# A change to a kernel

A Trainium2 kernel in raw Bass. Each change is traced through the code before it is run; then its result is given, and at the end why.

## The inputs

From the reference program:

~~~python
D_MODEL = 1024
BATCH = 1
SEQ = 256
DEPTH = 2
N_HEADS = 8
QK_NOPE_DIM = 128
QK_ROPE_DIM = 64
QK_DIM = QK_NOPE_DIM + QK_ROPE_DIM
V_HEAD_DIM = 128
Q_LORA_RANK = 384
KV_LORA_RANK = 256
ROPE_THETA = 10000.0
Q_BLOCK = 128
POOL_WINDOWS = (2, 4, 8, 16)
N_POOL_GROUPS = 4
POOL_GROUP_DIM = 128
POOL_DIM = N_POOL_GROUPS * POOL_GROUP_DIM
N_BRANCHES = 2
IN_DIM = POOL_DIM + Q_LORA_RANK + KV_LORA_RANK + QK_ROPE_DIM + N_BRANCHES * D_MODEL
SPLIT_POINTS = (POOL_DIM,
                POOL_DIM + Q_LORA_RANK,
                POOL_DIM + Q_LORA_RANK + KV_LORA_RANK,
                POOL_DIM + Q_LORA_RANK + KV_LORA_RANK + QK_ROPE_DIM)
D_FF = 2816
NORM_EPS = 1e-6
kernel_name = "macaron_gated_pool_mla_trunk"
_drawn_inputs = setup_inputs
def setup_inputs(seed: int = 0) -> dict:
    key = jax.random.key(seed)
    ks = jax.random.split(key, 24)
    f32 = jnp.float32
    def w(k, shape, fan_in):
        return jax.random.normal(k, shape, f32) * (fan_in ** -0.5)
    def gain(k, shape):
        return 1.0 + 0.02 * jax.random.normal(k, shape, f32)
    L, D = DEPTH, D_MODEL
    offsets = jax.random.randint(ks[1], (BATCH, 1), 0, 4096, dtype=jnp.int32)
    positions = offsets + jnp.arange(SEQ, dtype=jnp.int32)[None, :]
    return {
        "x": jax.random.normal(ks[0], (BATCH, SEQ, D), f32),
        "positions": positions,
        "norm_ffn1": gain(ks[2], (L, D)),
        "ffn1_up": w(ks[3], (L, D, 2 * D_FF), D),
        "ffn1_down": w(ks[4], (L, D_FF, D), D_FF),
        "norm_mix": gain(ks[5], (L, D)),
        "w_in": w(ks[6], (L, D, IN_DIM), D),
        "b_gate": 0.02 * jax.random.normal(ks[7], (L, N_BRANCHES * D), f32),
        "pool_maps": w(ks[8], (L, N_POOL_GROUPS, POOL_GROUP_DIM, POOL_GROUP_DIM), POOL_GROUP_DIM),
        "pool_scale": 1.0 + 0.1 * jax.random.normal(ks[9], (L, POOL_DIM), f32),
        "w_pool_proj": w(ks[10], (L, POOL_DIM, D), POOL_DIM),
        "q_latent_norm": gain(ks[11], (L, Q_LORA_RANK)),
        "w_uq": w(ks[12], (L, Q_LORA_RANK, N_HEADS * QK_DIM), Q_LORA_RANK),
        "kv_latent_norm": gain(ks[13], (L, KV_LORA_RANK)),
        "w_ukv": w(ks[14], (L, KV_LORA_RANK, N_HEADS * (QK_NOPE_DIM + V_HEAD_DIM)), KV_LORA_RANK),
        "w_attn_proj": w(ks[15], (L, N_HEADS * V_HEAD_DIM, D), N_HEADS * V_HEAD_DIM),
        "w_out": w(ks[16], (L, D, D), D),
        "norm_ffn2": gain(ks[17], (L, D)),
        "ffn2_up": w(ks[18], (L, D, 2 * D_FF), D),
        "ffn2_down": w(ks[19], (L, D_FF, D), D_FF),
        "final_norm": gain(ks[20], (D,)),
    }
def setup_inputs(seed=0):
    import zlib
    import numpy as np
    out = dict(_drawn_inputs(seed))
    spreads = {}
    factors = {'norm_ffn1': 4.667,
     'norm_mix': 4.07,
     'b_gate': 8.0,
     'q_latent_norm': 8.0,
     'kv_latent_norm': 8.0,
     'norm_ffn2': 5.67,
     'final_norm': 2.956}
    for name, (base, spread) in spreads.items():
        noise = np.random.default_rng([zlib.crc32(name.encode()), seed]).standard_normal(out[name].shape)
        drawn = base * np.exp(spread * noise) if base else spread * noise
        out[name] = __import__('jax').numpy.asarray(drawn.astype(out[name].dtype))
    for name, factor in factors.items():
        out[name] = (out[name] * factor).astype(out[name].dtype)
    return out
~~~

## The kernel

This version passes the check below. Parts that the changes do not touch are left out, as marked.

~~~python
import numpy as np
from contextlib import ExitStack
import concourse.bass as bass
from concourse import mybir
F32 = mybir.dt.float32
F32R = mybir.dt.float32r
I32 = mybir.dt.int32
ACT = mybir.ActivationFunctionType
ALU = mybir.AluOpType
AX = mybir.AxisListType
P = 128
S, D, DEPTH = 256, 1024, 2
TB = S // P
KD = D // P
HEADS, NOPE, ROPE, VD = 8, 128, 64, 128
QK = NOPE + ROPE
QR, KVR = 384, 256
WINDOWS = (2, 4, 8, 16)
PG = len(WINDOWS)
RAMP = max(WINDOWS)
POOL = PG * P
FF = 2816
EPS = 1e-6
THETA = 10000.0
SCALE = float(QK) ** -0.5
MASKED = -1e30
CH = 256
NCH = FF // CH
KCH = CH // P
GROUP = 2048
RING = 3
N512 = 512
PAIRS = HEADS // 2
C_POOL, C_Q, C_KV, C_GATE = 0, POOL, POOL + QR, POOL + QR + KVR + ROPE
KVW = KVR + ROPE
FFN_GROUPS = 3 * NCH
M_Q, M_KV, M_POOL, M_G0, M_G1, M_G2, M_MAPS, M_G3 = 0, 2, 4, 6, 8, 10, 12, 13
M_PAIR = 15
M_PP = M_PAIR + 2 * PAIRS
M_AP = M_PP + 2
M_WO = M_AP + 4
MIX_GROUPS = M_WO + 4
MIX0 = FFN_GROUPS
FFN2_0 = FFN_GROUPS + MIX_GROUPS
GROUPS = 2 * FFN_GROUPS + MIX_GROUPS
UPS = (NCH, 1, NCH - 1)
assert GROUPS % RING == 0 and FFN2_0 % RING == 0 and FFN_GROUPS % RING == 0
ROUND = 1.5 * 2.0 ** 23
TWO_PI = (6.28125, float(np.float32(0.0019350051879882812)), 3.0199159819344e-07)
PI_LOW = float(np.nextafter(np.float32(np.pi), np.float32(0)))
ROT_STEPS = 5 + TB + 2 * 8 + 6
QN, QRO, KN, VV = range(4)
PART_ORDER = [(p, part) for p in range(2) for part in (QN, QRO, KN, VV)]
PART_ORDER += [(2, QN), (2, QRO), (2, KN), (3, QN), (3, QRO), (2, VV), (3, KN), (3, VV)]
GU_BANK, TR_BANK = 4, 6
NORM_T_BANK = ((6, 7), (0, 2))
MERGE_T_BANK = ((6, 7), (3, 1))
def shape_constants():
# ... lines 59 to 61 left out
    window = np.zeros((S, PG, S), np.float32)
    inv_count = np.zeros((PG, S), np.float32)
    for g, w in enumerate(WINDOWS):
        inside = (t[:, None] <= t[None, :]) & (t[:, None] > t[None, :] - w)
        count = np.minimum(t + 1, w)
        window[:, g] = inside - np.eye(S) * count[None, :]
        inv_count[g] = np.float32(1.0) / count.astype(np.float32)
    window = np.concatenate([window[:P].reshape(P, -1), window[P:, :, P:].reshape(P, -1)], axis=1)
    half = ROPE // 2
# ... lines 71 to 73 left out
    freq_f = np.tile(freq, 4)[:, None] * np.ones((1, S), np.float32)
    phase_f = np.repeat([quarter, quarter, 0, 0], half)[:, None] * np.ones((1, S), np.float32)
    sign_f = np.repeat([1, 1, -1, 1], half)[:, None] * np.ones((1, S), np.float32)
    freq_t = np.tile(freq, 4 * TB)[None] * np.ones((P, 1), np.float32)
    phase_t = np.tile(np.repeat([quarter, quarter, 0, 0], half), TB)[None] * np.ones((P, 1), np.float32)
    sign_t = np.tile(np.repeat([1, 1, -1, 1], half), TB)[None] * np.ones((P, 1), np.float32)
    rotary = np.stack([np.concatenate([a, b], axis=1) for a, b in
                       ((freq_f, freq_t), (phase_f, phase_t), (sign_f, sign_t))], axis=1)
    return {
        "c_ident": ident, "c_causal": causal, "c_window": window.astype(np.float32),
        "c_inv_count": np.ascontiguousarray(inv_count[None, :, :RAMP]), "c_rotary": rotary.astype(np.float32),
    }
class Event:
    def __init__(self, sem, per_layer, first=0):
        self.sem, self.per_layer, self.first = sem, per_layer, first
    def upto(self, layer, n):
        return layer * self.per_layer + (n + self.first)
def trunk(nc, x_in, positions, gains, ffn1_up, ffn1_down, w_in, b_gate, pool_maps, pool_scale,
          w_pool_proj, q_latent_norm, w_uq, kv_latent_norm, w_ukv, w_attn_proj, w_out,
          ffn2_up, ffn2_down, c_ident, c_causal, c_window, c_inv_count, c_rotary, out):
    with ExitStack() as ctx:
        def sb(name, shape, dt=F32):
            return ctx.enter_context(nc.sbuf_tensor(name, shape, dt))
        def sem(name):
            return ctx.enter_context(nc.semaphore(name))
        def event(name, per_layer, first=0):
            return Event(sem(name), per_layer, first)
        x = sb("x", [P, TB, D])
        xs = sb("xs", [P, TB, D])
        raw = sb("raw", [P, RING, GROUP])
        w_hi = sb("w_hi", [P, RING, GROUP], F32R)
        w_lo = sb("w_lo", [P, RING, GROUP], F32R)
        xT = sb("xT", [P, 2, KD, S], F32R)
        pair1 = sb("pair1", [P, 2, KD, S], F32R)
# ... lines 108 to 116 left out
        causal_r = sb("causal_r", [P, P], F32R)
        inv_count = sb("inv_count", [P, PG, RAMP])
        gain = sb("gain", [P, D])
        lat_gain = sb("lat_gain", [P, QR + KVR])
        angle = sb("angle", [P, 2 * S])
        rot = sb("rot", [P, 2 * S])
        pscale = sb("pscale", [P, DEPTH, PG])
        stat = sb("stat", [P, 32])
        psum = ctx.enter_context(nc.psum_tensor("psum", [P, 8, N512], F32))
# ... lines 126 to 138 left out
        def pair(p, part):
            buf = (xT, pair1)[p % 2]
            return buf[:, :, 2 * part:2 * part + 2, :]
        NSQ, NMS, NRS = 0, 2, 4
        LSQ, LMS, LRS = 6, 10, 14
        SMX, SNM, SSUM, SINV = 18, 22, 26, 28
        stat2 = sb("stat2", [P, 2, 16])
        half_neg, neg_one = sb("half_neg", [P, 2]), sb("neg_one", [P, 4])
        table_junk = sb("table_junk", [P, 1])
        pos_col_i, pos_col = sb("pos_col_i", [P, TB], I32), sb("pos_col", [P, TB])
        rotary = gates[:, 0, 0:6 * S].rearrange("p (c n) -> p c n", c=3)
        freq, phase, sign = (rotary[:, i, :] for i in range(3))
        pos_row_i = gates[:, 0, 6 * S:7 * S].bitcast(I32)
        pos_row = gates[:, 0, 7 * S:8 * S]
        product = gates[:, 0, 6 * S:8 * S]
        turns = gates[:, 1, 0:2 * S]
        causal_f = turns[:, 0:P]
        window_f = gates[:, 1, 2 * S:8 * S]
        square_junk = scores[:, :, :].rearrange("p a n -> p (a n)")[:, 0:D]
        ROWS = (slice(0, S), slice(S, 2 * S), slice(2 * S, 2 * S + P), slice(2 * S + P, 3 * S))
        loads_begun = sem("loads_begun")
        raw_landed = [sem(f"raw_landed{i}") for i in range(RING)]
        x_landed = [sem(f"x_landed{t}") for t in range(TB)]
        ident_landed, gain0_landed = sem("ident_landed"), sem("gain0_landed")
        const_landed, out_landed = sem("const_landed"), sem("out_landed")
        gain_landed, latg_landed, bias_landed = sem("gain_landed"), sem("latg_landed"), sem("bias_landed")
        w_hi_done = event("w_hi_done", GROUPS)
        w_lo_done = event("w_lo_done", GROUPS, RING)
        w_used = event("w_used", GROUPS, RING)
        exponent_set, pos_landed = sem("exponent_set"), sem("pos_landed")
        out_rows = sem("out_rows")
        rot_step, rotary_ready = sem("rot_step"), event("rotary_ready", 1)
        QUARTERS = 2 * TB
# ... lines 172 to 209 left out
        def blk(t):
            return slice(t * P, (t + 1) * P)
        def flat(v, i):
            return v[:, i].rearrange("p a n -> p (a n)")
        def products(eng, L, ev, i, t, g):
            if t == 0:
                eng.wait_ge(ev.sem, ev.upto(L, i + 1))
            else:
                eng.wait_ge(w_used.sem, w_used.upto(L, g + 1))
        def quarter(s, h, t):
            return QUARTERS * (s - 1) + TB * h + t + 1
        def half(h):
            return slice(h * N512, (h + 1) * N512)
        def part_count(p, part):
            return PART_ORDER.index((p, part)) + 1
        def y_ready(eng, L, s, h, t):
            n = TB * h + t
            if s != 2:
                g = FFN_GROUPS if s == 1 else GROUPS
                if n == 3:
                    eng.wait_ge(w_used.sem, w_used.upto(L, g))
                else:
                    eng.wait_ge(y_done.sem, y_done.upto(L, (0 if s == 1 else 5) + n + 1))
            elif t == 0:
                eng.wait_ge(y_done.sem, y_done.upto(L, 3 + h + 1))
            else:
                eng.wait_ge(w_used.sem, w_used.upto(L, MIX0 + M_WO + 2 * h + 2))
        def tr_view(bank):
            return psum[:, bank, :].rearrange("p (k n) -> p k n", k=4)
        def hid_cols(j):
            return slice(KCH * S, 2 * KCH * S) if isinstance(j, int) and j == NCH - 1 else slice(0, KCH * S)
        def gu_group(f, j):
            return f * FFN2_0 + (1 if isinstance(j, int) and j == 0 else 3 * j)
        def part_products(eng, L, p, part):
            products(eng, L, part_done, 2 * p + part // 2, part % 2, MIX0 + M_PAIR + 2 * p + part // 2)
        def banks(b):
            return psum[:, b:b + 2, :].rearrange("p b n -> p (b n)")
        def mix_source(m, L):
            def rows(w, a, k, c0, n):
                return w[L, a * P:(a + k) * P, c0:c0 + n].rearrange("(k p) n -> p k n", p=P)
# ... lines 250 to 279 left out
            def dst(a, b):
                return lambda s: s[:, 0:3 * N512].rearrange("p (k h n) -> p k h n", k=3, n=P)[:, :, 2:4, a:b]
            def src(a, b):
                return lambda s: s[:, 0:6 * QK].rearrange("p (k h n) -> p k h n", k=3, h=2)[:, :, :, a:b]
# ... lines 284 to 290 left out
        def _(sp):
            def load(L, q, r, src, dst=None):
                if dst is None:
                    k, n = src.shape[1:]
                    dst = raw[:, r, 0:k * n].rearrange("p (k n) -> p k n", k=k)
                sp.wait_ge(w_lo_done.sem, w_lo_done.upto(L, RING * q + r + 1 - RING))
                sp.sem_inc(loads_begun, 1)
                sp.dma_start(dst, src).then_inc(raw_landed[r], 16)
            def load_up(L, f, q, r, j, a):
                src = ups[f][L, a * 4 * P:(a + 1) * 4 * P, :].rearrange("(k p) (u n) -> p k u n", p=P, u=2)
                dst = raw[:, r, :].rearrange("p (k u n) -> p k u n", k=4, u=2)
                load(L, q, r, src[:, :, 0, bass.ds(j * CH, CH)], dst[:, :, 0, :])
                sp.dma_start(dst[:, :, 1, :], src[:, :, 1, bass.ds(j * CH, CH)]).then_inc(raw_landed[r], 16)
            def load_down(L, f, q, r, j):
                load(L, q, r, downs[f][L, bass.ds(j * CH, CH), :].rearrange("(k p) n -> p k n", p=P))
            def ffn(L, f):
                q0 = f * FFN2_0 // RING
                load_up(L, f, q0, 0, 0, 0)
                load_up(L, f, q0, 1, 0, 1)
                with nc.sync.Fori(1, NCH) as j:
                    load_up(L, f, q0 + j - 1, 2, j, 0)
                    load_up(L, f, q0 + j, 0, j, 1)
                    load_down(L, f, q0 + j, 1, j - 1)
                load_down(L, f, q0 + NCH - 1, 2, NCH - 1)
            with nc.sync.Fori(0, DEPTH) as L:
                ffn(L, 0)
                for m in range(MIX_GROUPS):
                    load(L, (MIX0 + m) // RING, m % RING, mix_source(m, L))
                ffn(L, 1)
            out_v = out.rearrange("b (t p) d -> p (b t) d", p=P)
            for t in range(TB):
                sp.wait_ge(out_rows, t + 1)
                sp.dma_start(out_v[:, t], xs[:, t, :]).then_inc(out_landed, 16)
            sp.wait_ge(out_landed, 16 * TB)
        @block.gpsimd
        def _(pool):
            def broadcast(dst, src, landed):
                return pool.dma_start(dst, src.to_broadcast(list(dst.shape))).then_inc(landed, 16)
            pool.memset(half_neg[:, :], -0.5).then_inc(exponent_set, 1)
            pool.memset(neg_one[:, :], -1.0).then_inc(exponent_set, 1)
            pool.wait_ge(raw_landed[1], 32)
            pool.dma_start(rotary, c_rotary).then_inc(pos_landed, 16)
            pool.dma_start(pos_row_i, positions[0:1, :].to_broadcast([P, S])).then_inc(pos_landed, 16)
            with nc.allow_non_contiguous_dma(reason="256 positions"):
                pool.dma_start(pos_col_i[:, :], positions.rearrange("b (t p) -> p (b t)", p=P)).then_inc(pos_landed, 16)
            pool.dma_start(causal_f, c_causal).then_inc(const_landed, 16)
            pool.dma_start(window_f, c_window).then_inc(const_landed, 16)
            broadcast(inv_count[:, :], c_inv_count, const_landed)
            with nc.allow_non_contiguous_dma(reason="1024 scales"):
                pool.dma_start(pscale[:, :, :], pool_scale.rearrange("l (g p) -> p l g", p=P)).then_inc(const_landed, 16)
            def rsqrt(dst, src, width, done):
                return pool.tensor_tensor(dst, src, half_neg[:, 0:width], ALU.pow).then_inc(done.sem, 1)
            def norm_rsqrt(L, s):
                for t in range(TB):
                    pool.wait_ge(ms_done.sem, ms_done.upto(L, TB * s + t + 1))
                    rsqrt(stat[:, NRS + t:NRS + t + 1], stat[:, NMS + t:NMS + t + 1], 1, rstd_done)
            step = [0]
            def rot_op(ins):
                step[0] += 1
                ins.then_inc(rot_step, 1)
                pool.wait_ge(rot_step, step[0])
            def scalar(dst, a, c0, op0, c1=None, op1=None):
                if op1 is None:
                    rot_op(pool.tensor_scalar(dst, a, c0, None, op0))
                else:
                    rot_op(pool.tensor_scalar(dst, a, c0, c1, op0, op1))
            def tensor(dst, a, b, op):
                rot_op(pool.tensor_tensor(dst, a, b, op))
            def rotary_angles():
                pool.wait_ge(pos_landed, 16 * 3)
                rot_op(pool.tensor_copy(pos_row, pos_row_i))
                rot_op(pool.tensor_copy(pos_col[:, :], pos_col_i[:, :]))
                tensor(angle[:, 0:S], pos_row, freq[:, 0:S], ALU.mult)
                for t in range(TB):
                    cols = slice(S + t * P, S + (t + 1) * P)
                    tensor(angle[:, cols], freq[:, cols], pos_col[:, t:t + 1].to_broadcast([P, P]), ALU.mult)
                pool.wait_ge(const_landed, 16 * 4)
                pool.wait_ge(ident_landed, 16)
                rot_op(pool.tensor_copy(ident_r[:, :], ident[:, :]))
                rot_op(pool.tensor_copy(causal_r[:, :], causal_f))
                for unit in (1024.0, 1.0):
                    scalar(turns, angle[:, :], 1.0 / (2 * np.pi * unit), ALU.mult, ROUND, ALU.add)
                    scalar(turns, turns, -ROUND, ALU.add)
                    for c in TWO_PI:
                        scalar(product, turns, -c * unit, ALU.mult)
                        tensor(angle[:, :], product, angle[:, :], ALU.add)
                tensor(angle[:, :], angle[:, :], phase, ALU.add)
                scalar(turns, angle[:, :], PI_LOW, ALU.is_gt, -2 * np.pi, ALU.mult)
                tensor(angle[:, :], angle[:, :], turns, ALU.add)
                scalar(angle[:, :], angle[:, :], PI_LOW, ALU.min, -PI_LOW, ALU.max)
                tensor(angle[:, :], angle[:, :], sign, ALU.mult)
                rot_op(pool.tensor_copy(window[:, :], window_f))
            def normalise(L, p):
                row, st = scores[:, p % 2, :], stat2[:, p % 2, :]
                pool.wait_ge(exp_done.sem, exp_done.upto(L, p + 1))
                pool.tensor_tensor(st[:, 12:16], st[:, 8:12], neg_one[:, :], ALU.pow).then_inc(inv_done.sem, 1)
                pool.wait_ge(inv_done.sem, inv_done.upto(L, p + 1))
                for cols, i, n in ((slice(0, 2 * S), 12, S), (slice(2 * S, 3 * S), 14, P)):
                    v = row[:, cols].rearrange("p (h n) -> p h n", h=2)
                    last = pool.tensor_tensor(v, v, st[:, i:i + 2].unsqueeze(2).to_broadcast([P, 2, n]), ALU.mult)
                last.then_inc(prob_done.sem, 1)
            def next_gain(L, s):
                pool.wait_ge(normed.sem, normed.upto(L, quarter(s, 1, TB - 1)))
                broadcast(gain[:, :], gains[bass.ds(L * 3 + s + 1, 1), :], gain_landed)
            pool.wait_ge(exponent_set, 2)
            def opening(L):
                pool.wait_ge(w_hi_done.sem, w_hi_done.upto(L, 1))
                pool.tensor_tensor(w_lo[:, 0, :], raw[:, 0, :], w_hi[:, 0, :].bitcast(F32),
                                   ALU.subtract).then_inc(w_lo_done.sem, 1)
                norm_rsqrt(L, 0)
            def rest(L):
                broadcast(lat_gain[:, 0:QR], q_latent_norm[bass.ds(L, 1), :], latg_landed)
                broadcast(lat_gain[:, QR:QR + KVR], kv_latent_norm[bass.ds(L, 1), :], latg_landed)
                for t in range(TB):
                    broadcast(gates[:, t, :], b_gate[bass.ds(L, 1), :], bias_landed)
                next_gain(L, 0)
                next_gain(L, 1)
                norm_rsqrt(L, 1)
                for i in range(2):
                    pool.wait_ge(lat_ms.sem, lat_ms.upto(L, i + 1))
                    rs = stat[:, LRS + 2 * i:LRS + 2 * i + 2]
                    rsqrt(rs, stat[:, LMS + 2 * i:LMS + 2 * i + 2], 2, lat_rstd)
                    pool.wait_ge(lat_rstd.sem, lat_rstd.upto(L, i + 1))
                    pool.tensor_tensor(rs, rs, stat[:, NRS:NRS + TB], ALU.mult).then_inc(lat_scale.sem, 1)
                for p in range(PAIRS):
                    normalise(L, p)
                next_gain(L, 2)
                norm_rsqrt(L, 2)
            opening(0)
            rotary_angles()
            assert step[0] == ROT_STEPS, step[0]
            with nc.gpsimd.Fori(1, DEPTH) as L:
                rest(L - 1)
                opening(L)
            rest(DEPTH - 1)
            norm_rsqrt(DEPTH, 0)
        @block.scalar
        def _(act):
            def split(L, q, r, m=None, twos=0):
                per_layer = GROUPS // RING + 2 * UPS[r]
                act.wait_ge(raw_landed[r], (L * per_layer + q + 1 + twos) * 16)
                act.wait_ge(w_used.sem, w_used.upto(L, RING * q + r + 1 - RING))
                for dst, src in split_pieces(m):
                    last = act.activation(dst(w_hi[:, r, :]), src(raw[:, r, :]), ACT.Copy)
                last.then_inc(w_hi_done.sem, 1)
            def split_mix(L, m):
                if m < MIX_GROUPS:
                    split(L, (MIX0 + m) // RING, m % RING, m, UPS[m % RING])
                else:
                    r = m - MIX_GROUPS
                    split(L, FFN2_0 // RING, r, None, UPS[r] + 1)
            def high(L, after, n, dst, src, done):
                act.wait_ge(after.sem, after.upto(L, n))
                act.activation(dst, src, ACT.Copy).then_inc(done.sem, 1)
            def squares(L, s):
                for t in range(TB):
                    act.wait_ge(x_ready.sem, x_ready.upto(L, quarter(s, 1, t)))
                    if t:
                        act.wait_ge(sq_done.sem, sq_done.upto(L, TB * s + t))
                    act.activation(square_junk, x[:, t, :], ACT.Square,
                                   accum_out=stat[:, NSQ + t:NSQ + t + 1]).then_inc(sq_done.sem, 1)
            def norm(L, s, h):
                for t in range(TB):
                    high(L, norm_tr, quarter(s, h, t), xT[:, 0, 4 * h:4 * h + 4, blk(t)],
                         tr_view(NORM_T_BANK[h][t]), norm_hi)
            def rstd(t):
                return stat[:, NRS + t:NRS + t + 1]
            def silu(L, f, j):
                if isinstance(j, int) and j == 0:
                    act.wait_ge(rstd_done.sem, rstd_done.upto(L, 2 * TB * f + TB))
                for t in range(TB):
                    products(act, L, gu_done, f * NCH + j, t, gu_group(f, j))
                    act.activation(silu_sb[:, t, :], psum[:, GU_BANK + t, 0:CH], ACT.Silu,
                                   scale=rstd(t)).then_inc(silu_done.sem, 1)
            def hidden(L, f, j):
                high(L, hid_tr, f * NCH + j + 1, small_T[:, 0, hid_cols(j)], psum[:, TR_BANK, :], hid_hi)
            def ffn(L, f):
                q0 = f * FFN2_0 // RING
                u0, u2 = f * UPS[0], f * UPS[2]
                silu(L, f, 0)
                split(L, q0 + 1, 0, None, u0 + 2)
                with nc.scalar.Fori(1, NCH - 1) as j:
                    split(L, q0 + j, 1, None, (f + 1) * UPS[1])
                    hidden(L, f, j - 1)
                    split(L, q0 + j, 2, None, u2 + j + 1)
                    silu(L, f, j)
                    split(L, q0 + j + 1, 0, None, u0 + j + 2)
                j = NCH - 1
                split(L, q0 + j, 1, None, (f + 1) * UPS[1])
                hidden(L, f, j - 1)
                split(L, q0 + j, 2, None, u2 + UPS[2])
                silu(L, f, j)
                if f == 0:
                    split_mix(L, 0)
                hidden(L, f, j)
            def operands(L, p, which):
                for part in which:
                    src = psum[:, 2 + part, :]
                    if part == QRO:
                        high(L, rope_done, p + 1, flat(pair(p, part), 0), src, part_hi)
                        continue
                    if part == VV and p >= 2:
                        act.wait_ge(pv_done.sem, pv_done.upto(L, p - 1))
                    part_products(act, L, p, part)
                    act.activation(flat(pair(p, part), 0), src, ACT.Copy).then_inc(part_hi.sem, 1)
            def softmax(L, p):
                row = scores[:, p % 2, :]
                st = stat2[:, p % 2, :]
                act.wait_ge(bias_done.sem, bias_done.upto(L, p + 1))
                for i, (cols, bank) in enumerate(zip(ROWS, (6, 6, 7, 7))):
                    n = cols.stop - cols.start
                    src = psum[:, bank, (i % 2) * n:(i % 2 + 1) * n]
                    last = act.activation(row[:, cols], src, ACT.Exp, scale=SCALE,
                                          bias=st[:, 4 + i:5 + i], accum_out=st[:, 8 + i:9 + i])
                last.then_inc(exp_done.sem, 1)
            def probs(L, p):
                high(L, prob_tr, p + 1, small_T[:, 0, 0:3 * S], banks(0)[:, 0:3 * S], prob_hi)
            def heads_out(L, p):
                high(L, pv_done, p + 1, flat(oT[:, :, 2 * p:2 * p + 2, :], 0), psum[:, 0, :], o_hi)
            def gate(L, c):
                for t in range(TB):
                    g = gates[:, t, c * N512:(c + 1) * N512]
                    act.wait_ge(gate_biased.sem, gate_biased.upto(L, TB * c + t + 1))
                    act.activation(g, g, ACT.Sigmoid).then_inc(gate_sig.sem, 1)
            def latent_squares(L, i):
                done, m, bank, dst, n = ((q_done, M_Q, 4, qlat_s, QR), (kv_done, M_KV, 2, kvlat_s, KVR))[i]
                for t in range(TB):
                    products(act, L, done, 0, t, MIX0 + m + 1)
                    act.wait_ge(rstd_done.sem, rstd_done.upto(L, TB + t + 1))
                    c = LSQ + 2 * i + t
                    act.activation(dst[:, t, 0:n], psum[:, bank + t, 0:n], ACT.Square, scale=rstd(t),
                                   accum_out=stat[:, c:c + 1]).then_inc(lat_sq.sem, 1)
            def latent(L, i):
                for t in range(TB):
                    high(L, lat_tr, 2 * i + t + 1, latT[:, 0, 3 * i:3 * i + 3, blk(t)],
                         psum[:, (4, 2)[i] + t, 0:3 * P].rearrange("p (k n) -> p k n", k=3), lat_hi)
# ... lines 527 to 599 left out
            def merge_norm(L, h):
                for t in range(TB):
                    high(L, mrg_tr, TB * h + t + 1, xT[:, 0, 4 * h:4 * h + 4, blk(t)],
                         tr_view(MERGE_T_BANK[h][t]), mrg_hi)
            act.dma_start(ident[:, :], c_ident).then_inc(ident_landed, 16)
            act.dma_start(x[:, 0, :], x_in[0, blk(0), :]).then_inc(x_landed[0], 16)
            act.dma_start(gain[:, :], gains[0:1, :].to_broadcast([P, D])).then_inc(gain0_landed, 16)
            act.dma_start(x[:, 1, :], x_in[0, blk(1), :]).then_inc(x_landed[1], 16)
            act.wait_ge(exponent_set, 1)
            act.activation(table_junk[:, :], half_neg[:, 0:1], ACT.Silu)
            with nc.scalar.Fori(0, DEPTH) as L:
                split(L, 0, 0, None, 1)
                norm(L, 0, 0)
                split(L, 0, 1, None, 1)
                squares(L, 0)
                split(L, 0, 2, None, 1)
                norm(L, 0, 1)
                ffn(L, 0)
# ... lines 618 to 622 left out
                mixer(L)
                split(L, FFN2_0 // RING, 2, None, UPS[2] + 1)
                norm(L, 2, 1)
                squares(L, 2)
                ffn(L, 1)
            squares(DEPTH, 0)
        @block.vector
        def _(dve):
            def mul_add(dst, a, c, b):
                return dve.scalar_tensor_tensor(out=dst, in0=a, scalar=c, in1=b, op0=ALU.mult, op1=ALU.add)
            def times(dst, a, b):
                return dve.tensor_tensor(dst, a, b, ALU.mult)
            def minus(dst, a, b):
                return dve.tensor_tensor(dst, a, b, ALU.subtract)
            def split(L, q, r, m=None):
                dve.wait_ge(w_hi_done.sem, w_hi_done.upto(L, RING * q + r + 1))
                for dst, src in split_pieces(m):
                    last = minus(dst(w_lo[:, r, :]), src(raw[:, r, :]), dst(w_hi[:, r, :].bitcast(F32)))
                last.then_inc(w_lo_done.sem, 1)
            def split_mix(L, m):
                if m < MIX_GROUPS:
                    split(L, (MIX0 + m) // RING, m % RING, m)
                else:
                    split(L, FFN2_0 // RING, m - MIX_GROUPS)
            def low(L, high_done, n, dst, src, hi, done):
                dve.wait_ge(high_done.sem, high_done.upto(L, n))
                minus(dst, src, hi.bitcast(F32)).then_inc(done.sem, 1)
            def update(L, s, h, t):
                y_ready(dve, L, s, h, t)
                bank = 2 * t + h
                mul_add(x[:, t, half(h)], psum[:, bank, :], 1.0 if s == 2 else 0.5,
                        x[:, t, half(h)]).then_inc(x_ready.sem, 1)
                dve.wait_ge(x_ready.sem, x_ready.upto(L, quarter(s, h, t)))
                gained(L, s, h, t)
            def gained(L, s, h, t):
                times(xs[:, t, half(h)], x[:, t, half(h)], gain[:, half(h)]).then_inc(normed.sem, 1)
            def mean_squares(L, s):
                for t in range(TB):
                    dve.wait_ge(sq_done.sem, sq_done.upto(L, TB * s + t + 1))
                    dve.tensor_scalar(stat[:, NMS + t:NMS + t + 1], stat[:, NSQ + t:NSQ + t + 1], 1.0 / D, EPS,
                                      ALU.mult, ALU.add).then_inc(ms_done.sem, 1)
            def norm_low(L, s, h, t):
                low(L, norm_hi, quarter(s, h, t), xT[:, 1, 4 * h:4 * h + 4, blk(t)],
                    tr_view(NORM_T_BANK[h][t]), xT[:, 0, 4 * h:4 * h + 4, blk(t)], norm_lo)
            def rstd(t):
                return stat[:, NRS + t:NRS + t + 1]
# ... lines 669 to 681 left out
            def hidden_product(L, f, j):
                for t in range(TB):
                    n = (f * NCH + j) * TB + t + 1
                    dve.wait_ge(silu_done.sem, silu_done.upto(L, n))
                    dve.scalar_tensor_tensor(out=act_sb[:, t, :], in0=psum[:, GU_BANK + t, CH:2 * CH], scalar=rstd(t),
                                             in1=silu_sb[:, t, :], op0=ALU.mult, op1=ALU.mult).then_inc(act_done.sem, 1)
            def hidden(L, f, j):
                low(L, hid_hi, f * NCH + j + 1, small_T[:, 1, hid_cols(j)], psum[:, TR_BANK, :],
                    small_T[:, 0, hid_cols(j)], hid_lo)
            def ffn(L, f):
                q0 = f * FFN2_0 // RING
                hidden_product(L, f, 0)
                split(L, q0 + 1, 0)
                with nc.vector.Fori(1, NCH - 1) as j:
                    split(L, q0 + j, 1)
                    hidden(L, f, j - 1)
                    split(L, q0 + j, 2)
                    hidden_product(L, f, j)
                    split(L, q0 + j + 1, 0)
                j = NCH - 1
                split(L, q0 + j, 1)
                hidden(L, f, j - 1)
                split(L, q0 + j, 2)
                hidden_product(L, f, j)
                if f == 0:
                    split_mix(L, 0)
                hidden(L, f, j)
            def gate(L, c):
                for t in range(TB):
                    g = gates[:, t, c * N512:(c + 1) * N512]
                    dve.wait_ge(bias_landed, (L + 1) * 16 * TB)
                    products(dve, L, gate_done, c, t, MIX0 + (M_G0, M_G1, M_G2, M_G3)[c] + 1)
                    mul_add(g, psum[:, t, :], rstd(t), g).then_inc(gate_biased.sem, 1)
            def latent_norm(L, i):
                bank, dst, n, g0 = ((4, qlat_s, QR, 0), (2, kvlat_s, KVR, QR))[i]
                dve.wait_ge(lat_scale.sem, lat_scale.upto(L, i + 1))
                dve.wait_ge(latg_landed, (L + 1) * 32)
                for t in range(TB):
                    c = LRS + 2 * i + t
                    last = dve.scalar_tensor_tensor(out=dst[:, t, 0:n], in0=psum[:, bank + t, 0:n],
                                                    scalar=stat[:, c:c + 1], in1=lat_gain[:, g0:g0 + n],
                                                    op0=ALU.mult, op1=ALU.mult)
                last.then_inc(lat_normed.sem, 1)
            def latent_mean_squares(L, i):
                n = (QR, KVR)[i]
                dve.wait_ge(lat_sq.sem, lat_sq.upto(L, 2 * i + 2))
                dve.tensor_scalar(stat[:, LMS + 2 * i:LMS + 2 * i + 2], stat[:, LSQ + 2 * i:LSQ + 2 * i + 2],
                                  1.0 / n, EPS, ALU.mult, ALU.add).then_inc(lat_ms.sem, 1)
# ... lines 730 to 744 left out
            def latent(L, i):
                for t in range(TB):
                    low(L, lat_hi, 2 * i + t + 1, latT[:, 1, 3 * i:3 * i + 3, blk(t)],
                        psum[:, (4, 2)[i] + t, 0:3 * P].rearrange("p (k n) -> p k n", k=3),
                        latT[:, 0, 3 * i:3 * i + 3, blk(t)], lat_lo)
            def pool_scale_rows(L, i):
                products(dve, L, pool_done, 0, i, MIX0 + M_MAPS)
                src = banks(6)
                if i == 0:
                    sums, means = (v.rearrange("p (g n) -> p g n", g=PG) for v in (src, tmp))
                    times(means[:, :, 0:RAMP], sums[:, :, 0:RAMP], inv_count[:, :, :])
                    last = times(means[:, :, RAMP:], sums[:, :, RAMP:],
                                 inv_count[:, :, RAMP - 1:RAMP].to_broadcast([P, PG, S - RAMP]))
                else:
                    scale = pscale[:, bass.ds(L, 1), :].rearrange("p l g -> p (l g)")
                    last = dve.tensor_tensor(tmp.rearrange("p (g n) -> p g n", g=PG),
                                             src.rearrange("p (g n) -> p g n", g=PG),
                                             scale.unsqueeze(2).to_broadcast([P, PG, S]), ALU.mult)
                last.then_inc(pool_scaled.sem, 1)
            def pool_low(L, i):
                dst = (poolT, mixT)[i]
                low(L, pool_hi, i + 1, flat(dst, 1), tmp, flat(dst, 0), pool_lo)
            def operands(L, p, which, ahead=None):
                for part in which:
                    src = psum[:, 2 + part, :]
                    if part == QRO:
                        part_products(dve, L, p, part)
                        both = src.rearrange("p (h n) -> p h n", h=2)
                        times(both, both, rot_f.unsqueeze(1).to_broadcast([P, 2, S])).then_inc(rope_done.sem, 1)
                    low(L, part_hi, part_count(p, part), flat(pair(p, part), 1), src, flat(pair(p, part), 0), part_lo)
            def maxima(L, p):
                st = stat2[:, p % 2, :]
                two = lambda v: v.rearrange("p (h n) -> p h n", h=2)
                dve.wait_ge(score_done.sem, score_done.upto(L, p + 1))
                dve.tensor_reduce(st[:, 0:2], two(psum[:, 6, :]), AX.X, ALU.max)
                dve.tensor_reduce(st[:, 2:4], two(psum[:, 7, 0:S]), AX.X, ALU.max).then_inc(max_done.sem, 1)
                dve.wait_ge(max_done.sem, max_done.upto(L, p + 1))
                dve.tensor_scalar(st[:, 4:8], st[:, 0:4], -SCALE, None, ALU.mult).then_inc(bias_done.sem, 1)
            def probs(L, p):
                low(L, prob_hi, p + 1, small_T[:, 1, 0:3 * S], banks(0)[:, 0:3 * S], small_T[:, 0, 0:3 * S], prob_lo)
            def heads_out(L, p):
                o = oT[:, :, 2 * p:2 * p + 2, :]
                low(L, o_hi, p + 1, flat(o, 1), psum[:, 0, :], flat(o, 0), o_lo)
            def gate_a(L, n):
                for t in range(TB):
                    g = gates[:, t, n * N512:(n + 1) * N512]
                    products(dve, L, a_done, n, t, MIX0 + M_PP + n)
                    times(g, g, psum[:, 2 + 2 * n + t, :]).then_inc(a_gated.sem, 1)
            def gate_b(L, n):
                for t in range(TB):
                    cols = slice(n * N512, (n + 1) * N512)
                    products(dve, L, b_done, n, t, MIX0 + M_AP + 2 + n)
                    times(xs[:, t, cols], gates[:, t, D + n * N512:D + (n + 1) * N512],
                          psum[:, 2 + 2 * n + t, :]).then_inc(b_gated.sem, 1)
                    dve.wait_ge(b_gated.sem, b_gated.upto(L, TB * n + t + 1))
                    dve.tensor_tensor(xs[:, t, cols], xs[:, t, cols], gates[:, t, cols], ALU.add).then_inc(merged.sem, 1)
            def merge_low(L, h):
                for t in range(TB):
                    low(L, mrg_hi, TB * h + t + 1, xT[:, 1, 4 * h:4 * h + 4, blk(t)],
                        tr_view(MERGE_T_BANK[h][t]), xT[:, 0, 4 * h:4 * h + 4, blk(t)], mrg_lo)
            def mixer(L):
# ... lines 806 to 815 left out
                for t in range(TB):
                    dve.wait_ge(xp_hi.sem, xp_hi.upto(L, t + 1))
                    dve.scalar_tensor_tensor(out=xpt[:, 1, t, :], in0=psum[:, 6 + t, :], scalar=rstd(t),
                                             in1=xpt[:, 0, t, :].bitcast(F32), op0=ALU.mult,
                                             op1=ALU.subtract).then_inc(xp_lo.sem, 1)
                split_mix(L, 8)
                split_mix(L, 9)
# ... lines 823 to 859 left out
                operands(L, 3, (KN,))
                split_mix(L, 24)
                probs(L, 1)
                maxima(L, 2)
                split_mix(L, 25)
                operands(L, 3, (VV,))
                heads_out(L, 1)
                dve.wait_ge(gate_sig.sem, gate_sig.upto(L, 4 * TB))
                gate_a(L, 0)
                probs(L, 2)
                maxima(L, 3)
                split_mix(L, 26)
                heads_out(L, 2)
                probs(L, 3)
                gate_a(L, 1)
                split_mix(L, 27)
                heads_out(L, 3)
                split_mix(L, 28)
                split_mix(L, 29)
                gate_b(L, 0)
                split_mix(L, 30)
                merge_low(L, 0)
                gate_b(L, 1)
                split_mix(L, 31)
                merge_low(L, 1)
                split_mix(L, 32)
            dve.sem_inc(w_lo_done.sem, 1)
            dve.wait_ge(x_landed[0], 16)
            dve.sem_inc(w_lo_done.sem, RING - 1)
            dve.wait_ge(gain0_landed, 16)
            for t in range(TB):
                dve.wait_ge(x_landed[t], 16)
                gained(0, 0, 0, t)
            for t in range(TB):
                gained(0, 0, 1, t)
            dve.sem_inc(x_ready.sem, QUARTERS)
            with nc.vector.Fori(0, DEPTH) as L:
                norm_low(L, 0, 0, 0)
                norm_low(L, 0, 0, 1)
                dve.wait_ge(w_lo_done.sem, w_lo_done.upto(L, 1))
                split(L, 0, 1)
                mean_squares(L, 0)
                split(L, 0, 2)
                norm_low(L, 0, 1, 0)
                norm_low(L, 0, 1, 1)
                ffn(L, 0)
                split_mix(L, 1)
                boundary(L, 1, (lambda: None, lambda: split_mix(L, 2)))
                mixer(L)
                def first_groups():
                    split_mix(L, 33)
                    split_mix(L, 34)
                boundary(L, 2, (first_groups, lambda: split(L, FFN2_0 // RING, 2)))
                ffn(L, 1)
                dve.wait_ge(gain_landed, (L * 3 + 3) * 16)
                for h in range(2):
                    for t in range(TB):
                        update(L, 3, h, t)
            mean_squares(DEPTH, 0)
            dve.wait_ge(norm_tr.sem, norm_tr.upto(DEPTH, quarter(0, 0, TB - 1)))
            for t in range(TB):
                dve.wait_ge(rstd_done.sem, rstd_done.upto(DEPTH, t + 1))
                dve.tensor_scalar(xs[:, t, :], xs[:, t, :], rstd(t), None, ALU.mult).then_inc(out_rows, 1)
        @block.tensor
        def _(pe):
            def passes(dst, a_hi, a_lo, b_hi, b_lo, first, last):
                nc.tensor.matmul(dst, a_hi, b_hi, start=first, stop=False)
                nc.tensor.matmul(dst, a_hi, b_lo, start=False, stop=False)
                return nc.tensor.matmul(dst, a_lo, b_hi, start=False, stop=last)
            def wait(ev, L, n):
                pe.wait_ge(ev.sem, ev.upto(L, n))
            def weights(L, q, r):
                wait(w_lo_done, L, RING * q + r + 1)
                return w_hi[:, r, :], w_lo[:, r, :]
            def mix_weights(L, m):
                return weights(L, (MIX0 + m) // RING, m % RING)
            def tiles(dst, src, count, done=None):
                for k in range(count):
                    last = nc.tensor.transpose(dst[:, k * P:(k + 1) * P], src[:, k * P:(k + 1) * P], ident[:, :])
                if done is not None:
                    last.then_inc(done.sem, 1)
                return last
            def turn_norm(L, s, h, t):
                wait(normed, L, quarter(s, h, t))
                tiles(psum[:, NORM_T_BANK[h][t], :], xs[:, t, half(h)], 4, norm_tr)
            def turn_merged(L, h, t):
                wait(merged, L, TB * h + t + 1)
                tiles(psum[:, MERGE_T_BANK[h][t], :], xs[:, t, half(h)], 4, mrg_tr)
# ... lines 948 to 960 left out
            def first_product(L, s, w0, w1, width, bank, done):
                def first_half(t):
                    if t == 1:
                        turn_norm(L, s, 1, 0)
                    wait(norm_lo, L, quarter(s, 0, t))
                w = w0()
                project(w, width, bank, 0, xT, 2, before=first_half)
                turn_norm(L, s, 1, 1)
                w = w1()
                project(w, width, bank, 1, xT, 2, done, before=lambda t: wait(norm_lo, L, quarter(s, 1, t)))
            def turn_hidden(L, f, j):
                for t in range(TB):
                    wait(act_done, L, (f * NCH + j) * TB + t + 1)
                    for k in range(KCH):
                        last = nc.tensor.transpose(psum[:, TR_BANK, k * S + t * P:k * S + (t + 1) * P],
                                                   act_sb[:, t, k * P:(k + 1) * P], ident[:, :])
                last.then_inc(hid_tr.sem, 1)
# ... lines 978 to 995 left out
            def ffn(L, f):
# ... lines 997 to 999 left out
                def chunk(j, between=None):
                    w = weights(L, q0 + j - 1, 2)
                    project(w, N512, gu, 0, xT, 2,
                            before=lambda t: wait(act_done, L, (f * NCH + j - 1) * TB + t + 1))
                    turn_hidden(L, f, j - 1)
                    project(weights(L, q0 + j, 0), N512, gu, 1, xT, 2, gu_done)
                    down(L, f, q0 + j, 1, j - 1, between)
                def turn_last(i):
                    if i == 2:
                        turn_hidden(L, f, NCH - 1)
                def turn_next(i):
                    if i == 3:
                        turn_norm(L, 2 * f + 1, 0, 0)
                chunk(1)
                with nc.tensor.Fori(2, NCH - 1) as j:
                    chunk(j)
                chunk(NCH - 1, turn_last)
                down(L, f, q0 + NCH - 1, 2, NCH - 1, turn_next)
                turn_norm(L, 2 * f + 1, 0, 1)
            def free(L, p, part):
                if p:
                    wait(part_lo, L, part_count(p - 1, part))
            def pair_queries(L, p):
                hi, lo = mix_weights(L, M_PAIR + 2 * p)
                for part, tile0 in ((QN, 0), (QRO, 2)):
                    free(L, p, part)
                    for i in range(2):
                        for k in range(3):
                            cols = slice(k * N512 + (tile0 + i) * P, k * N512 + (tile0 + i + 1) * P)
                            last = passes(psum[:, 2 + part, i * S:(i + 1) * S], hi[:, cols], lo[:, cols],
                                          qlT[:, 0, k, :], qlT[:, 1, k, :], first=(k == 0), last=(k == 2))
                    if part == QN:
                        last.then_inc(part_done.sem, 1)
                last.then_inc(w_used.sem, 1)
# ... lines 1034 to 1043 left out
                def values(w, k):
                    return w[:, k * N512:(k + 1) * N512].rearrange("p (h c n) -> p h c n", h=2, c=2)[:, :, 1, :]
# ... lines 1046 to 1067 left out
            def turn_probs(L, p):
                wait(prob_done, L, p + 1)
                if p:
                    wait(o_lo, L, p)
                row = scores[:, p % 2, :]
                for i in range(2):
                    for dst, src in ((psum[:, 0, i * S:i * S + P], 2 * S + i * P),
                                     (psum[:, 0, i * S + P:(i + 1) * S], i * S),
                                     (psum[:, 1, i * P:(i + 1) * P], i * S + P)):
                        last = nc.tensor.transpose(dst, row[:, src:src + P], ident[:, :])
                last.then_inc(prob_tr.sem, 1)
            def pair_values(L, p):
                wait(prob_lo, L, p + 1)
                wait(part_lo, L, part_count(p, VV))
                v = pair(p, VV)
                for i in range(2):
                    c = slice(i * P, (i + 1) * P)
                    passes(psum[:, 0, i * S:(i + 1) * S], v[:, 0, 0, c], v[:, 1, 0, c],
                           small_T[:, 0, i * S:(i + 1) * S], small_T[:, 1, i * S:(i + 1) * S], first=True, last=False)
                    late = slice(2 * S + i * P, 2 * S + (i + 1) * P)
                    last = passes(psum[:, 0, i * S + P:(i + 1) * S], v[:, 0, 1, c], v[:, 1, 1, c],
                                  small_T[:, 0, late], small_T[:, 1, late], first=False, last=True)
                last.then_inc(pv_done.sem, 1)
            def latent(L, i):
                bank, src = ((4, qlat_s), (2, kvlat_s))[i]
                wait(lat_normed, L, i + 1)
                if i:
                    wait(krot_step, L, 4)
                for t in range(TB):
                    tiles(psum[:, bank + t, :], src[:, t, :], 3, lat_tr)
            def window_sums(L):
                wait(xp_lo, L, TB)
                for g in range(PG):
                    dst = psum[:, 6 + g // 2, (g % 2) * S:(g % 2 + 1) * S]
                    c = slice(g * P, (g + 1) * P)
                    early, late = window[:, g * S:(g + 1) * S], window[:, PG * S + g * P:PG * S + (g + 1) * P]
                    for i in range(2):
                        nc.tensor.matmul(dst, xpt[:, i, 0, c], early, start=(i == 0), stop=False)
                    for i in range(2):
                        last = nc.tensor.matmul(dst[:, P:], xpt[:, i, 1, c], late, start=False, stop=(i == 1))
                last.then_inc(pool_done.sem, 1)
            def pool_mix(L):
                hi, lo = mix_weights(L, M_MAPS)
                wait(pool_lo, L, 1)
                for g in range(PG):
                    c = slice(g * P, (g + 1) * P)
                    last = passes(psum[:, 6 + g // 2, (g % 2) * S:(g % 2 + 1) * S], hi[:, c], lo[:, c],
                                  poolT[:, 0, g, :], poolT[:, 1, g, :], first=True, last=True)
                last.then_inc(w_used.sem, 1)
            def gate(L, c, m):
                project(mix_weights(L, m), N512, (0, 1), 0, xT, 2)
                project(mix_weights(L, m + 1), N512, (0, 1), 1, xT, 2, gate_done)
# ... lines 1120 to 1177 left out
                def merged_first(t):
                    if t:
                        turn_merged(L, 1, 0)
                    wait(mrg_lo, L, t + 1)
# ... lines 1182 to 1192 left out
            for t in range(TB):
                turn_norm(0, 0, 0, t)
            with nc.tensor.Fori(0, DEPTH) as L:
                ffn(L, 0)
                mixer(L)
                ffn(L, 1)
_CONSTANTS = ("c_ident", "c_causal", "c_window", "c_inv_count", "c_rotary")
_INS = ("ffn1_up", "ffn1_down", "w_in", "b_gate", "pool_maps", "pool_scale", "w_pool_proj", "q_latent_norm",
        "w_uq", "kv_latent_norm", "w_ukv", "w_attn_proj", "w_out", "ffn2_up", "ffn2_down")
def kernel(**inputs):
    import concourse.bacc as _bacc
    from concourse.bass_utils import run_bass_kernel_spmd as _run
    nc = _bacc.Bacc("TRN2", target_bir_lowering=False, num_devices=1)
    arrays = {name: np.ascontiguousarray(inputs[name]) for name in ("x", "positions") + _INS}
    rows = [inputs[name][layer] for layer in range(DEPTH) for name in ("norm_ffn1", "norm_mix", "norm_ffn2")]
    arrays["gains"] = np.ascontiguousarray(np.stack(rows + [inputs["final_norm"]]))
    arrays.update(shape_constants())
    names = ("x", "positions", "gains") + _INS + _CONSTANTS
    args = [nc.dram_tensor(name + "_dram", arrays[name].shape, mybir.dt.from_np(arrays[name].dtype),
                           kind="ExternalInput").ap() for name in names]
    out = nc.dram_tensor("out_dram", arrays["x"].shape, F32, kind="ExternalOutput").ap()
# ... lines 1214 to 1217 left out
~~~

## The check

Each version is built for the chip and then run in the instruction-level simulator with its race detector on. The run must end, and the outputs must be finite and agree with the reference within bounds. A version can fail by a data race, a semaphore race, a deadlock, NaN or inf, wrong values, a read of memory that it has not written, or a refusal by the build. The simulator fills memory that was never written with NaN and refuses most reads of bytes that still belong to an earlier tile.

## Change 1, to the kernel above

~~~diff
--- before.py
+++ after.py
@@ -328,16 +328,17 @@
                 return pool.dma_start(dst, src.to_broadcast(list(dst.shape))).then_inc(landed, 16)
             pool.memset(half_neg[:, :], -0.5).then_inc(exponent_set, 1)
             pool.memset(neg_one[:, :], -1.0).then_inc(exponent_set, 1)
-            pool.wait_ge(raw_landed[1], 32)
-            pool.dma_start(rotary, c_rotary).then_inc(pos_landed, 16)
-            pool.dma_start(pos_row_i, positions[0:1, :].to_broadcast([P, S])).then_inc(pos_landed, 16)
-            with nc.allow_non_contiguous_dma(reason="256 positions"):
-                pool.dma_start(pos_col_i[:, :], positions.rearrange("b (t p) -> p (b t)", p=P)).then_inc(pos_landed, 16)
-            pool.dma_start(causal_f, c_causal).then_inc(const_landed, 16)
-            pool.dma_start(window_f, c_window).then_inc(const_landed, 16)
-            broadcast(inv_count[:, :], c_inv_count, const_landed)
-            with nc.allow_non_contiguous_dma(reason="1024 scales"):
-                pool.dma_start(pscale[:, :, :], pool_scale.rearrange("l (g p) -> p l g", p=P)).then_inc(const_landed, 16)
+            def load_tables():
+                pool.wait_ge(raw_landed[1], 32)
+                pool.dma_start(rotary, c_rotary).then_inc(pos_landed, 16)
+                pool.dma_start(pos_row_i, positions[0:1, :].to_broadcast([P, S])).then_inc(pos_landed, 16)
+                with nc.allow_non_contiguous_dma(reason="256 positions"):
+                    pool.dma_start(pos_col_i[:, :], positions.rearrange("b (t p) -> p (b t)", p=P)).then_inc(pos_landed, 16)
+                pool.dma_start(causal_f, c_causal).then_inc(const_landed, 16)
+                pool.dma_start(window_f, c_window).then_inc(const_landed, 16)
+                broadcast(inv_count[:, :], c_inv_count, const_landed)
+                with nc.allow_non_contiguous_dma(reason="1024 scales"):
+                    pool.dma_start(pscale[:, :, :], pool_scale.rearrange("l (g p) -> p l g", p=P)).then_inc(const_landed, 16)
             def rsqrt(dst, src, width, done):
                 return pool.tensor_tensor(dst, src, half_neg[:, 0:width], ALU.pow).then_inc(done.sem, 1)
             def norm_rsqrt(L, s):
@@ -393,11 +394,6 @@
                 pool.wait_ge(normed.sem, normed.upto(L, quarter(s, 1, TB - 1)))
                 broadcast(gain[:, :], gains[bass.ds(L * 3 + s + 1, 1), :], gain_landed)
             pool.wait_ge(exponent_set, 2)
-            def opening(L):
-                pool.wait_ge(w_hi_done.sem, w_hi_done.upto(L, 1))
-                pool.tensor_tensor(w_lo[:, 0, :], raw[:, 0, :], w_hi[:, 0, :].bitcast(F32),
-                                   ALU.subtract).then_inc(w_lo_done.sem, 1)
-                norm_rsqrt(L, 0)
             def rest(L):
                 broadcast(lat_gain[:, 0:QR], q_latent_norm[bass.ds(L, 1), :], latg_landed)
                 broadcast(lat_gain[:, QR:QR + KVR], kv_latent_norm[bass.ds(L, 1), :], latg_landed)
@@ -416,14 +412,13 @@
                     normalise(L, p)
                 next_gain(L, 2)
                 norm_rsqrt(L, 2)
-            opening(0)
+            load_tables()
+            norm_rsqrt(0, 0)
             rotary_angles()
             assert step[0] == ROT_STEPS, step[0]
-            with nc.gpsimd.Fori(1, DEPTH) as L:
-                rest(L - 1)
-                opening(L)
-            rest(DEPTH - 1)
-            norm_rsqrt(DEPTH, 0)
+            with nc.gpsimd.Fori(0, DEPTH) as L:
+                rest(L)
+                norm_rsqrt(L, 3)
         @block.scalar
         def _(act):
             def split(L, q, r, m=None, twos=0):
@@ -894,9 +889,9 @@
                 gained(0, 0, 1, t)
             dve.sem_inc(x_ready.sem, QUARTERS)
             with nc.vector.Fori(0, DEPTH) as L:
+                split(L, 0, 0)
                 norm_low(L, 0, 0, 0)
                 norm_low(L, 0, 0, 1)
-                dve.wait_ge(w_lo_done.sem, w_lo_done.upto(L, 1))
                 split(L, 0, 1)
                 mean_squares(L, 0)
                 split(L, 0, 2)
~~~

### Trace

1. The diff, hunk by hunk.
   - Hunk 1 wraps the Pool table DMAs (`rotary`, `pos_row_i`, `pos_col_i`, `causal_f`, `window_f`, `inv_count`, `pscale`; semaphores `pos_landed`, `const_landed`; the wait on `raw_landed[1]`) in `load_tables()`.
   - Hunk 2 deletes `opening`: the Pool subtract into `w_lo[:, 0, :]`, its `w_hi_done` wait, its `w_lo_done` increment, and `norm_rsqrt(L, 0)`.
   - Hunk 3 calls `load_tables()`, `norm_rsqrt(0, 0)`, `rotary_angles()`, then a Pool loop from 0 of `rest(L)` and `norm_rsqrt(L, 3)`. It touches `stat` columns NMS and NRS, `ms_done`, `rstd_done`.
   - Hunk 4 adds `split(L, 0, 0)` on the Vector queue ahead of `norm_low` and drops the wait on `w_lo_done.upto(L, 1)`.

2. Hunk 1: do the tables still load before use, in the same order? `pool.wait_ge(exponent_set, 2)` now precedes the DMAs. Both increments come from the two Pool memsets above it, so that wait is met without any other engine. `load_tables()` precedes `rotary_angles()`, which waits `pos_landed` at 48 and `const_landed` at 64. Three DMAs give 48 and four give 64. The destinations in `gates` are next written by `rest(0)`, which follows the rotary steps, each awaited through `rot_step`. Nothing moved past a consumer.

3. Can the `raw_landed[1]` wait at 32 be met by the wrong increments? Slot 1 receives two DMAs of 16 in the first `load_up`. The third DMA into slot 1 is `load_down` with q = 1, whose wait is `w_lo_done.upto(0, 2)` = 2 + 3 = 5. That needs two splits done beyond the initial 3, and the second follows the scalar split of slot 1, itself waiting for 32. So 32 means both landed. The Trainium skill's DMA page warns that in-flight transfers sharing a semaphore can fill an intermediate count; here the target is the full count of both.

4. Hunk 4, the moved subtract. `split` does `dve.wait_ge(w_hi_done.sem, w_hi_done.upto(L, RING * q + r + 1))`: q = 0, r = 0 gives `upto(L, 1)`, the value that the Pool waited for. It writes `w_lo[:, 0, :]` from `raw[:, 0, :]` and `w_hi[:, 0, :].bitcast(F32)`. `split_pieces` is left out; called with `m=None` it also serves groups 1 and 2 of `raw`. All operands are SBUF and start at partition 0, so the instruction is legal on this engine and raises no quadrant question.

5. Counts on `w_lo_done`. The start increments give 1 + (RING - 1) = 3. First trip: `split(0, 0, 0)` gives 4, `split(0, 0, 1)` 5, `split(0, 0, 2)` 6. The tensor queue waits `upto(0, 1)` = 4 for group 0. In layer 1, group 0 makes GROUPS + 4, and `upto(1, 1)` = GROUPS + 1 + 3 agrees. Formerly two engines incremented and the dropped wait ordered Vector's next split increments after the Pool's; now every increment comes from the Vector queue. Could a sequencer `sem_inc(RING - 1)` be unordered with the first split? It sits before the `x_landed` waits on the same sequencer, ahead of the split's dispatch. No consumer of value 4 can be released early, since only 3 exist before the subtract completes.

6. Does overwriting `w_lo` slot 0 race with the tensor engine's last readers? The scalar split waits `w_used.upto(L, 1 - RING)` = GROUPS·L - 2 + 3 = GROUPS·L + 1. For layer 1 that covers the last group that used slot 0, since GROUPS % RING is 0: slot 0 last held group GROUPS - 3, counted GROUPS - 2, plus first 3. Then `w_hi_done` passes the order to the Vector engine. The chain is closed.

7. Deadlock question: the Vector queue now blocks on `w_hi_done` before `norm_low`. The scalar queue starts the layer with `split(L, 0, 0, None, 1)` and then `norm(L, 0, 0)`, so its split does not need any `norm_low`. Layer 0: it needs `raw_landed[0]` = 32; the loads need `w_lo_done` at 1, given by the first `sem_inc`, and the second DMA carries no further wait. Layer 1: the SP load needs slot 0's earlier split, done in `ffn(0, 1)`; `w_used` comes from tensor work before the last `update`, which precedes the loop's end on the Vector queue. `normed` comes from `update` and from the `gained` calls, all before the new split, so `turn_norm` and `norm_tr` of the first half are not held. No cycle.

8. Hunk 3, `norm_rsqrt(L, 3)`: wait values are `ms_done.upto(L, 7)` and `upto(L, 8)`. The declaration of `ms_done` is among left-out lines; `mean_squares` uses `TB * s + t + 1` with s up to 2, and the passing code waits `upto(DEPTH, 1)` after two layers of six increments, which fixes the per-layer count at 6 with nothing spare. Then `upto(0, 7)` = `upto(1, 1)`, and the last trip waits 13 and 14 for `mean_squares(DEPTH, 0)`, which makes 12 + 2 = 14. `rstd_done` counts 2 first, then 4 + 2 per trip: 14 at the end, matching `rstd_done.upto(DEPTH, t + 1)` = 13, 14.

9. The removed `w_hi_done` wait also kept the Pool behind scalar work of the previous layer. Can NRS now be overwritten while it is still read? `norm_rsqrt(0, 3)` waits `ms_done` of layer 1. That follows `sq_done`, hence `squares(1, 0)`, which the scalar queue runs after all silu reads, whose `silu_done` the Vector queue awaited in `hidden_product`. Those products release `act_done` to the tensor engine, and `update(0, 3, ...)` waits for its output before `mean_squares(1, 0)`. All earlier rstd reads are ordered ahead.

10. Same question for `rest(1)`, which overwrites `gates` and `lat_gain`. It follows `norm_rsqrt(0, 3)`, so it lies behind layer 1's `ms_done`. The `gates` readers in layer 0 end with `gate_b`, whose `merged` the tensor engine awaits before the second FFN; the `lat_gain` reads end at `lat_normed`, awaited likewise. Both precede the `ms_done`.

11. Loop variable: `rest(L)` uses L in `bass.ds(L, 1)`, `L * 3 + s + 1` and `upto`; trips 0 and 1 give the layers that `L - 1` and `DEPTH - 1` gave. The gain rows are L·3 + 1 to 3, ending at 6, inside the 7 rows.

12. Weighing: the riskiest new access is the Vector write to `w_lo` slot 0, closed by the `w_hi_done` wait in `split`, behind the scalar queue's `w_used` wait. The release of `rest(1)` is closed by `ms_done`. No fault remains in the printed lines; a pass is the forecast.

Verdict before the run: it passes the check (chance of passing: 93 in 100).

### Result

The version passed the check.

## Why change 1 passed

A near version failed with a semaphore race:

~~~text
SemaphoreRace: Pool (I-531) increments semaphore 114:w_lo_done from 3 to 4 and is not ordered after SP (I-76)'s wait for it >= 2, which can be met by DVE (I-1600) (incremented it to 3) and also by this update: on hardware the wait may pass after either.
~~~

From that version to this one:

~~~diff
--- before.py
+++ after.py
@@ -395,8 +395,4 @@
                 broadcast(gain[:, :], gains[bass.ds(L * 3 + s + 1, 1), :], gain_landed)
             pool.wait_ge(exponent_set, 2)
-            def first_low(L):
-                pool.wait_ge(w_hi_done.sem, w_hi_done.upto(L, 1))
-                pool.tensor_tensor(w_lo[:, 0, :], raw[:, 0, :], w_hi[:, 0, :].bitcast(F32),
-                                   ALU.subtract).then_inc(w_lo_done.sem, 1)
             def rest(L):
                 broadcast(lat_gain[:, 0:QR], q_latent_norm[bass.ds(L, 1), :], latg_landed)
@@ -417,15 +413,11 @@
                 next_gain(L, 2)
                 norm_rsqrt(L, 2)
-            first_low(0)
             load_tables()
             norm_rsqrt(0, 0)
             rotary_angles()
             assert step[0] == ROT_STEPS, step[0]
-            with nc.gpsimd.Fori(1, DEPTH) as L:
-                rest(L - 1)
-                first_low(L)
-                norm_rsqrt(L, 0)
-            rest(DEPTH - 1)
-            norm_rsqrt(DEPTH, 0)
+            with nc.gpsimd.Fori(0, DEPTH) as L:
+                rest(L)
+                norm_rsqrt(L, 3)
         @block.scalar
         def _(act):
@@ -898,7 +890,7 @@
             dve.sem_inc(x_ready.sem, QUARTERS)
             with nc.vector.Fori(0, DEPTH) as L:
+                split(L, 0, 0)
                 norm_low(L, 0, 0, 0)
                 norm_low(L, 0, 0, 1)
-                dve.wait_ge(w_lo_done.sem, w_lo_done.upto(L, 1))
                 split(L, 0, 1)
                 mean_squares(L, 0)
~~~

The easiest break was the `w_lo_done` count at start-up. The Vector queue adds 1, then `RING - 1` = 2, so the count goes 1, 3. SP's load of slot 1 waits `upto(0, -1)` = 2. One further increment from another engine would also lift 1 to 2.

That is the near version's message: Pool's increment "from 3 to 4" against SP's wait "for it >= 2", which DVE's update also meets. There `first_low(0)` ran before `load_tables()`, so Pool had not waited on `raw_landed[1]`. SP's wait for 3 was not exposed: 1 + 1 falls short.

The passing version removes Pool as an incrementer. `split(L, 0, 0)` increments from the Vector queue, behind `dve.sem_inc(w_lo_done.sem, RING - 1)`, so the count is 3 before the split can add. The rule that the near version broke is that an increment which a wait did not count, and which could meet it in place of a counted one, must be ordered after that wait or after the increments that the wait counted.

In the earlier passing kernel `pool.wait_ge(raw_landed[1], 32)` stood before `opening(0)`. Those DMAs are issued after SP's wait for 2, so that line ordered Pool's increment.

On a chip. No chip run of this version is shown, and a pass in the simulator leaves that open.

The trace in hindsight. The forecast was right. Step 5 decided it: "now every increment comes from the Vector queue". It recounted 4, 5 and 6 correctly, but never tested SP's wait for 2, the one the near version broke on, and step 12 named another access as the riskiest.

Two statements were false. Step 2 says that the destinations in `gates` are "next written by `rest(0)`": the rotary steps themselves write over `pos_row_i` through `product` and over `causal_f` through `turns`. Each write comes after the last use, awaited through `rot_step`, so that conclusion stands. The other is in step 5: the `sem_inc(RING - 1)` "sits before the `x_landed` waits". It follows `dve.wait_ge(x_landed[0], 16)` and precedes only the later ones; the conclusion stands, since it still precedes the split.

Step 4 left `split_pieces` open, and step 8 inferred the per-layer count of `ms_done`, since its declaration and the `mean_squares` calls for s = 1 and 2 are in left-out lines. The pass settles both for the simulator.

To carry over. When a change moves an increment of a shared semaphore between engines, or moves the wait ahead of it, check each waiter's threshold for a second increment that could meet it unordered, including start-up `sem_inc` values.
